# A change to a kernel

A Trainium2 kernel in Tile. Each change is traced through the code before it is run; then its result is given, and at the end why.

## The inputs

From the reference program:

~~~python
D_MODEL = 1024
BATCH = 1
SEQ = 1024
DEPTH = 2
DEC_BATCH = 8
DEC_SEQ = 1
PAST_LEN = 8192
PAGE_SIZE = 128
N_MIXERS = 2
N_LRU = (DEPTH + 1) // 2
N_CMOD = DEPTH // 2
D_RNN = D_MODEL
N_RG_BLOCKS = 4
RG_BLOCK = D_RNN // N_RG_BLOCKS
RG_C = 8.0
LRU_CONV = 4
D_CONV = D_MODEL
CMOD_CONV = 31
D_FF = 3 * D_MODEL
FFN_CONV = 3
N_MEM = 256
XA_HEADS = 4
XA_HEAD_DIM = D_MODEL // XA_HEADS
EPS = 1e-6
kernel_name = "hybrid_rglru_conformer_convffn_step"
_first_inputs = setup_inputs
_narrow_inputs = setup_inputs
~~~

The reference program's inputs, by name, type and shape:

~~~text
x_prompt: float32 [1, 1024, 1024]
x_sample: float32 [8, 1, 1024]
state_lru_h: float32 [1, 8, 1024]
state_lru_conv: float32 [1, 8, 3, 1024]
state_cmod_conv: float32 [1, 8, 30, 1024]
state_ffn_conv: float32 [2, 8, 2, 3072]
cache_mem_k: float32 [2, 8, 256, 4, 256]
cache_mem_v: float32 [2, 8, 256, 4, 256]
mem_prompt: float32 [1, 256, 1024]
norm_mix: float32 [2, 1024]
norm_xa: float32 [2, 1024]
norm_ffn: float32 [2, 1024]
norm_final: float32 [1024]
lru_w_in: float32 [1, 1024, 2048]
lru_conv_w: float32 [1, 4, 1024]
lru_conv_b: float32 [1, 1024]
lru_wa: float32 [1, 4, 256, 256]
lru_ba: float32 [1, 1024]
lru_wx: float32 [1, 4, 256, 256]
lru_bx: float32 [1, 1024]
lru_lambda: float32 [1, 1024]
lru_w_out: float32 [1, 1024, 1024]
cm_w_pw1: float32 [1, 1024, 2048]
cm_b_pw1: float32 [1, 2048]
cm_dw_w: float32 [1, 31, 1024]
cm_dw_b: float32 [1, 1024]
cm_ln_g: float32 [1, 1024]
cm_ln_b: float32 [1, 1024]
cm_w_pw2: float32 [1, 1024, 1024]
mem_norm: float32 [2, 1024]
xa_w_q: float32 [2, 1024, 1024]
xa_w_kv: float32 [2, 1024, 2048]
xa_w_o: float32 [2, 1024, 1024]
ffn_w_up: float32 [2, 1024, 6144]
ffn_conv_w: float32 [2, 3, 3072]
ffn_conv_b: float32 [2, 3072]
ffn_w_down: float32 [2, 3072, 1024]
~~~

## The kernel

This version passes the check below. Parts that the changes do not touch are left out, as marked.

~~~python
from contextlib import ExitStack
import concourse.bass as bass
import concourse.tile as tile
from concourse import mybir
from concourse.masks import make_identity
from concourse._compat import with_exitstack
F32 = mybir.dt.float32
F32R = mybir.dt.float32r
AF = mybir.ActivationFunctionType
ALU = mybir.AluOpType
AX = mybir.AxisListType
PSUM = bass.MemoryType.PSUM
P = 128
D = 1024
KD = 8
NP = 1024
NS = 8
T = NP + NS
CH = 344
NCH = 3
NMEM = 256
# ... lines 22 to 26 left out
GS = 4
# ... lines 28 to 39 left out
WK = (0, 1, 2)
LAST = (0, 392, 776, 1032)
NSLOT = 38
NRAW = 3
NPART = 3
LOOK = 2
# ... lines 46 to 55 left out
):
    nc = tc.nc
    ctx.enter_context(tc.manual_schedule())
    V, S, G, PE = nc.vector, nc.scalar, nc.gpsimd, nc.tensor
    cp = ctx.enter_context(tc.tile_pool(name="cp", bufs=1))
    sp = ctx.enter_context(tc.tile_pool(name="sp", bufs=NSLOT))
    wp = ctx.enter_context(tc.tile_pool(name="wp", bufs=1))
# ... lines 63 to 72 left out
    def slot(name, shape=None, dt=F32):
        return sp.tile(shape or [P, T], dt, tag="s", name=nm(name))
# ... lines 75 to 82 left out
    def mmt():
        return banks["pool"].tile([P, NCH, 512], F32, tag="mm", name=nm("mm"))
    def qmt():
        return banks["pool"].tile([P, 2, 512], F32, tag="qm", name=nm("qm"))
    def aux():
        return pa.tile([P, 512], F32, tag="aux", name=nm("aux"))
    def v3(t):
        return t.rearrange("p (c t) -> p c t", c=NCH)
    def act(out, in_, func=AF.Copy, **kw):
        return S.activation(out=out, in_=in_, func=func, **kw)
    def tt(e, out, a, b, op):
        return e.tensor_tensor(out=out, in0=a, in1=b, op=op)
    def stt(out, a, sc, b, op0=ALU.mult, op1=ALU.add, **kw):
        return V.scalar_tensor_tensor(out=out, in0=a, scalar=sc, in1=b, op0=op0, op1=op1, **kw)
# ... lines 97 to 103 left out
    V.tensor_reduce(out=diag, in_=ident.rearrange("p (t c) -> p c t", t=4), axis=AX.X, op=ALU.add)
    zero = const([P, 32], "zero")
    G.memset(zero, 0.0)
    ones = const([P, P], "ones")
    G.memset(ones, 1.0)
    ones_mean = const([P, P], "ones_mean")
    G.memset(ones_mean, 1.0 / D)
    eps_t = const([P, 1], "eps_t")
    G.memset(eps_t, EPS)
    first = const([P, 1], "first")
    def part_tiles(name, shape=None):
        return (slot(name + "h", shape, F32R), slot(name + "l", shape, F32R))
    def split(parts, src, scale=None):
        h, l = parts
        if scale is None:
            act(h, src)
            tt(V, l, src, f32(h), ALU.subtract)
        else:
            act(h, src, scale=scale)
            stt(l, src, scale, f32(h), ALU.mult, ALU.subtract)
    def parts_of(name, src, e=None):
        h, l = part_tiles(name, list(src.shape))
        act(h, src)
        tt(e or V, l, src, f32(h), ALU.subtract)
        return (h, l)
    order = []
    def w_cols(key, src, nk=KD, n=P):
        order.append((key, [P, nk, n], src))
    def w_kvs(l):
        for cc in range(4):
            for kp in range(4):
                w_cols(("kv", l, cc, kp), w_kv[l, kp, cc], 2, 512)
    LRU_ORDER = ["r0", "r1", "r2", "r3", "g0", "r4", "r5", "g1", "r6", "r7", "g2", "b0", "b1", "b2",
                 "g3", "b3", "b4", "b5", "b6", "b7"]
    w_kvs(0)
    for o in LRU_ORDER:
        i = int(o[1])
        if o[0] == "g":
            order.append((("gates", i), [P, 2, 2, 256], w_gate[i]))
        else:
            w_cols(o, w_in[0, i + (8 if o[0] == "r" else 0)])
    for m in range(KD):
        w_cols(("lout", m), w_lout[0, m])
    def w_attn(l):
        for nme, w in (("q", w_q), ("o", w_o)):
            for m in range(KD):
# ... lines 150 to 157 stand in the diff
    w_attn(0)
    w_ffn(0)
    for j in JS:
        w_cols(("pw1", 8 + j), w_pw1[0, 8 + j])
        w_cols(("pw1", j), w_pw1[0, j])
    w_kvs(1)
    for m in range(KD):
        w_cols(("pw2", m), w_pw2[0, m])
    w_attn(1)
    w_ffn(1)
    wstate = {"cur": 0, "raw": 0, "made": 0, "low": 0, "skew": 0, "eng": V, "lim": len(order)}
    wraw, wmade = [], []
    class W:
        def __init__(self, shape):
            self.n = shape[1] // 2
            half = [shape[0], self.n, *shape[2:]]
            self.h = [wp.tile(half, F32R, tag="wh", name=nm("wh"), bufs=2 * NPART) for _ in range(2)]
            self.l = [wp.tile(half, F32R, tag="wl", name=nm("wl"), bufs=2 * NPART) for _ in range(2)]
        def __getitem__(self, part):
            t = (self.h, self.l)[part]
            return lambda k: t[k // self.n][:, k % self.n]
    def load_raw(n):
        while wstate["raw"] < min(n, len(order)):
            key, shape, src = order[wstate["raw"]]
            t = wp.tile(shape, F32, tag="w", name=nm("w"), bufs=NRAW)
            nc.sync.dma_start(out=t, in_=src)
            wraw.append(t)
            wstate["raw"] += 1
    def prep(n):
        while wstate["made"] < min(wstate["cur"] + n, wstate["lim"]):
            i = wstate["made"]
            load_raw(i + 1 + RAHEAD)
            w = W(order[i][1])
            for j in range(2):
                act(w.h[j], wraw[i][:, j * w.n:(j + 1) * w.n])
            wmade.append(w)
            wstate["made"] += 1
        prep_low(n)
    def prep_low(n):
        while wstate["low"] < min(wstate["made"], wstate["cur"] + max(n - wstate["skew"], 1)):
            i = wstate["low"]
            w = wmade[i]
            for j in range(2):
                tt(wstate["eng"], w.l[j], wraw[i][:, j * w.n:(j + 1) * w.n], f32(w.h[j]), ALU.subtract)
            wraw[i] = None
            wstate["low"] += 1
    def getw(key, look=LOOK):
        i = wstate["cur"]
        assert order[i][0] == key, (order[i][0], key)
        prep(1 + look)
        wstate["cur"] += 1
        return wmade[i]
# ... lines 210 to 215 left out
    def mms(ps, w, xs, ks, chunks, hooks=None, first=0, last=None, passes=(0, 1, 2)):
        last = len(xs) - 1 if last is None else last
# ... lines 218 to 226 left out
    def step(ps, w, xs, hooks=None):
        mms(ps, w, xs, range(len(xs)), range(NCH), hooks)
# ... lines 229 to 231 left out
        for key, n in rows:
# ... lines 233 to 238 left out
    def ca(key, m, i=0, n=1):
        return colA[:, m, offA[key] + i:offA[key] + i + n]
    def cb_(key, m, i=0, n=1):
        return colB[:, m, offB[key] + i:offB[key] + i + n]
# ... lines 243 to 245 left out
    S.dma_start(out=colM, in_=cols_m)
# ... lines 247 to 259 left out
    def mem_stats():
# ... lines 261 to 264 left out
        acc = slot("macc", [P, NMEM])
        V.tensor_reduce(out=acc, in_=sq[0].rearrange("p k t -> p t k"), axis=AX.X, op=ALU.add)
# ... lines 267 to 276 left out
    def kv_start(l, mem):
# ... lines 278 to 281 left out
        def half(hf):
# ... lines 283 to 290 left out
    def kv_cols(kv, cc, hooks=()):
        ps = mmt()
# ... lines 293 to 303 left out
        dst = kv.t[cc // 2]
# ... lines 305 to 328 left out
    def kv_head(l, h):
        raw = slot("kvraw", [P, D])
# ... lines 331 to 333 left out
    def norm_tile(st, m, xm, g):
# ... lines 335 to 343 left out
        parts = part_tiles("xg")
        split(parts, xm, g)
        return parts
    class Rms:
        def __init__(self, *accs):
            self.accs = accs
            self.t = slot("rstd")
        def part(self, c):
            cols = slice(c * CH, (c + 1) * CH)
            a = aux()
            for i, acc in enumerate(self.accs):
                PE.matmul(a[:, 0:CH], ones_mean, acc[:, cols], start=(i == 0), stop=(i == len(self.accs) - 1))
            act(self.t[:, cols], a[:, 0:CH], AF.Sqrt, bias=eps_t)
            V.reciprocal(out=self.t[:, cols], in_=self.t[:, cols])
    def lead(st, todo, hooks={}):
        r = Rms(st["acc"])
        held = None
        for i, ((key, xs), fin) in enumerate(todo):
            ps = mmt()
            w = getw(key)
            hk = {k: list(v) for k, v in hooks.get(i, {}).items()}
            if i == 1:
                for c in range(NCH):
                    hk.setdefault(WK[c], []).insert(0, lambda c=c: r.part(c))
            step(ps, w, xs, hk)
            if i == 0:
                held = (ps, fin)
                continue
            if i == 1:
                held[1](held[0], r.t)
            fin(ps, r.t)
            pump(2 if i < len(todo) - 1 else 0)
        return r.t
    xd = [x_cols] + [dram([KD, P, T], f"xd{i}") for i in range(1, 5)]
    def spill(i, m, xm):
        S.dma_start(out=xd[i][m], in_=xm)
    def reload(i, m):
        t = slot("x")
        nc.sync.dma_start(out=t, in_=xd[i][m])
        return t
    HT = T // 2
    HC = HT // 2
    def qprod(acc, w, x, first, last):
        n = 2 * len(x[0])
        for k in range(n):
            for i, (wi, xi) in enumerate(PASSES):
                for c in range(2):
                    PE.matmul(
                        acc[:, c, 0:HC], w[wi][:, k, :], x[xi][k // 2][:, k % 2, c * HC:(c + 1) * HC],
                        start=first and k == 0 and i == 0, stop=last and k == n - 1 and i == len(PASSES) - 1,
                        skip_group_check=True)
    def hv(t):
        return t.rearrange("p (c t) -> p c t", c=2)
    class Quarters:
        def __init__(self):
            self.y = {}
            self.t = {}
            self.ops = {n: ([None, None], [None, None]) for n in ("b11", "t1", "t2", "b21", "t3", "b22", "t4")}
        def tile(self, m, xm, g):
            for hf in range(2):
# ... lines 404 to 417 stand in the diff
        def high(self, n, i):
            h, l = self.ops[n]
            h[i], l[i] = part_tiles(n, [P, 2, HT])
            act(h[i], self.src(n, i))
        def low(self, n, i):
# ... lines 423 to 467 stand in the diff
            n = 2 * len(self.pairs)
            for key in ("cur", "made", "low"):
                wstate[key] = self.base + n
            wmade.extend([None] * (self.base + n - len(wmade)))
            wstate["lim"] = len(order) if not limits else limits.pop(0)
    st = {}
    xg = []
    def x_tile(m):
        xg.append(norm_tile(st, m, xt[m], ca("mix", m, 0)))
    ms = []
    kv_cols(kv0, 0, [lambda: (x_load(), ms.append(mem_stats())), x_load, lambda: (x_load(), ms[0]())])
    kv_cols(kv0, 1, [lambda: (x_tile(0), x_load(), x_load()), lambda: (x_tile(1), x_load()),
                     lambda: (x_tile(2), x_load()), x_load])
    load_b()
    kt = kv_kt(kv0)
# ... lines 483 to 489 left out
    act(sc_[:, 1, :], sc_[:, 0, :], AF.Exp, scale=-1.0)
    V.tensor_scalar(out=sc_[:, 2, :], in0=sc_[:, 1, :], scalar1=1.0, scalar2=None, op0=ALU.add)
    act(sc_[:, 3, :], sc_[:, 2, :], AF.Ln)
    V.tensor_scalar(out=sc_[:, 4, :], in0=sc_[:, 2, :], scalar1=-1.0, scalar2=None, op0=ALU.add)
    tt(V, sc_[:, 4, :], sc_[:, 1, :], sc_[:, 4, :], ALU.subtract)
    V.reciprocal(out=sc_[:, 5, :], in_=sc_[:, 2, :])
    tt(V, sc_[:, 4, :], sc_[:, 4, :], sc_[:, 5, :], ALU.mult)
    tt(V, sc_[:, 3, :], sc_[:, 3, :], sc_[:, 4, :], ALU.add)
    V.tensor_scalar(out=sc_[:, 5, :], in0=lam, scalar1=-1.0, scalar2=0.0, op0=ALU.mult, op1=ALU.max)
    tt(V, sc_[:, 3, :], sc_[:, 3, :], sc_[:, 5, :], ALU.add)
    V.tensor_scalar(out=c8[:, 0, :], in0=sc_[:, 3, :], scalar1=8.0, scalar2=None, op0=ALU.mult)
    V.tensor_scalar(out=c8[:, 1, :], in0=sc_[:, 3, :], scalar1=-8.0, scalar2=None, op0=ALU.mult)
    lru_s = const([P, KD, NS], "lru_s")
    tmp = slot("tmp", [P, KD, NS, 3])
    tt(V, tmp, colA[:, :, offA["stc"]:offA["stc"] + 24].rearrange("p m (b t) -> p m b t", t=3),
       bc(colA[:, :, offA["cw"]:offA["cw"] + 3], 2, [P, KD, NS, 3]), ALU.mult)
    V.tensor_reduce(out=lru_s, in_=tmp, axis=AX.X, op=ALU.add)
    lstash = const([P, KD, 20], "lstash")
    xl, sgm, yl = {}, {}, {}
    def conv_taps(out, src, taps, n):
        for s_, w in taps:
            stt(out[:, s_:n], src[:, 0:n - s_], w, out[:, s_:n])
    late = []
    def flush():
        while late:
            late.pop(0)()
    def rec_fin(j):
        def fin(ps, rstd, mid=None):
            r = slot("rec")
            tt(V, v3(r), ps[:, :, 0:CH], v3(rstd), ALU.mult)
            if mid:
                mid()
            V.tensor_copy(lstash[:, j, 0:11], r[:, NP - 3:T])
            c = slot("cv")
            V.tensor_scalar(out=c, in0=r, scalar1=ca("cw", j, 3), scalar2=ca("cb", j), op0=ALU.mult, op1=ALU.add)
            conv_taps(c, r, [(1, ca("cw", j, 2)), (2, ca("cw", j, 1)), (3, ca("cw", j, 0))], NP)
            tt(V, c[:, NP:T], c[:, NP:T], lru_s[:, j, :], ALU.add)
            late.append(lambda: xl.update({j: parts_of("xl", c)}))
        return fin
    def gate_hooks(b):
        w = getw(("gates", b), look=0)
        hk = {}
# ... lines 532 to 542 left out
    def lru_chain(b):
        js = (2 * b, 2 * b + 1)
        a, a2 = {}, {}
        def one():
            for j in js:
# ... lines 548 to 551 left out
                th = sgm[(0, j)]
# ... lines 553 to 556 left out
        def two():
            for j in js:
                th = sgm[(0, j)]
# ... lines 560 to 562 left out
        def three():
            for j in js:
                u = sgm[(1, j)]
                tt(V, u, u, sgm[(0, j)], ALU.mult)
            for j in js:
                u, y = sgm[(1, j)], yl[j]
                V.tensor_tensor_scan(out=y[:, 0:NP], data0=a[j][:, 0:NP], data1=u[:, 0:NP], initial=0.0,
                                     op0=ALU.mult, op1=ALU.add)
                tt(V, y[:, NP:T], a[j][:, NP:T], ca("sth", j, 0, NS), ALU.mult)
                tt(V, y[:, NP:T], y[:, NP:T], u[:, NP:T], ALU.add)
                V.tensor_copy(lstash[:, j, 11:20], y[:, NP - 1:T])
        return [one, two, three]
    op = {}
    def gate_fin(j):
        def fin(ps, rstd, mid=None):
            g = slot("gate")
            tt(V, v3(g), ps[:, :, 0:CH], v3(rstd), ALU.mult)
            if mid:
                mid()
            act(g, g, AF.Gelu_apprx_tanh)
            def rest():
                tt(V, g, g, yl[j], ALU.mult)
                op[j] = parts_of("op", g)
            late.append(rest)
        return fin
    wstate["skew"] = 1
    rstd = lead(st, [(("r0", xg), rec_fin(0)), (("r1", xg), rec_fin(1))])
    o = [n for n in LRU_ORDER[2:]]
    pieces = []
    while o:
        n = o.pop(0)
        w = getw(n)
        hk, blk = None, None
        if o and o[0][0] == "g":
            blk = int(o.pop(0)[1])
            hk = gate_hooks(blk)
        if len(pieces) == 1:
            hk = hk or {}
            hk.setdefault(0, []).append(pieces.pop(0))
        ps = mmt()
        step(ps, w, xg, hk)
        prep(1 + LOOK)
        def mid():
            flush()
            if pieces:
                pieces.pop(0)()
            if blk is not None:
                pieces.extend(lru_chain(blk))
# ... lines 611 to 617 stand in the diff
        if pair:
            done = [mmt(), mmt()]
            w = [getw(key + (0,), look=1), getw(key + (1,), look=0)]
            for k in range(KD):
                pair(k)
                if k == PQ:
                    prep(1)
                for n in ((0, 2), (1,)):
# ... lines 626 to 632 stand in the diff
                step(ps, getw(key + (m,)), ops, hooks.get(m))
            xm = xs[m]
            tt(V, v3(xm), ps[:, :, 0:CH], v3(xm), ALU.add)
            if quarters:
                quarters.tile(m, xm, g(m))
                norm_tile(st, m, xm, None)
            else:
                xg.append(norm_tile(st, m, xm, g(m)))
# ... lines 641 to 653 stand in the diff
    def cols_to_rows(stash, n, name):
        r = slot(name, [n, D])
        for g in range(2):
            a = aux()
            for i in range(4):
                PE.transpose(a[0:n, i * P:(i + 1) * P], stash[:, 4 * g + i, :], ident)
            act(r[:, g * 512:(g + 1) * 512], a[0:n, :])
        return r
    def lru_states():
        r = cols_to_rows(lstash, 20, "lrows")
        G.dma_start(out=o_lru_conv_p[0, 0], in_=r[0:3, :])
        G.dma_start(out=o_lru_conv_s[0, :, 2, :], in_=r[3:11, :])
# ... lines 666 to 674 stand in the diff
        osm = small("osm", [P, KD, NS])
        class Head:
            def __init__(self, h):
                self.h = h
                self.raw = kv_head(l, h)
                self.mx, self.p, self.PT, self.x2 = {}, {}, {}, {}
            def KVh(self):
                self.kv = part_tiles("kvp", [P, D])
                act(self.kv[0], self.raw)
            def KVl(self):
                tt(V, self.kv[1], self.raw, f32(self.kv[0]), ALU.subtract)
            def S(self, i):
                a = aux()
                for t in range(2):
                    c0 = (2 * i + t) * P
                    for n, (qi, ki) in enumerate(PASSES):
# ... lines 691 to 697 left out
                V.tensor_scalar(out=mx[:, 1, :], in0=mx[:, 0, :], scalar1=-ISQ, scalar2=None, op0=ALU.mult)
# ... lines 699 to 701 left out
                for t in range(2):
                    act(p[:, t, :], av[:, t, :], AF.Exp, scale=ISQ, bias=mx[:, 1, t:t + 1],
                        accum_out=mx[:, 2, t:t + 1])
            def N(self, i, e=G):
                mx, p = self.mx.pop(i), self.p[i]
                V.reciprocal(out=mx[:, 3, :], in_=mx[:, 2, :])
                for t in range(2):
                    e.tensor_scalar(out=p[:, t, :], in0=p[:, t, :], scalar1=mx[:, 3, t:t + 1], scalar2=0.0,
                                    op0=ALU.mult, op1=ALU.add)
            def T(self, i):
                if i % 2 == 0:
                    self.PT[i // 2] = part_tiles("PT", [P, 2, 512])
                p = self.p.pop(i)
# ... lines 715 to 726 left out
                    o[m] = slot("of", [P, NP]) if spilled else part_tiles("o")
# ... lines 728 to 813 left out
        def q_fin(m):
            def fin(ps, rstd):
                t = slot("qf")
                tt(V, v3(t), ps[:, :, 0:CH], v3(rstd), ALU.mult)
                q8[m] = small("q8", [P, NS])
                V.tensor_copy(q8[m], t[:, NP:T])
                hi, lo = q[m] = part_tiles("q")
                act(hi, t)
                if m % 2 and m > 1:
                    H[m // 2].KVl()
                tt(V, lo, t, f32(hi), ALU.subtract)
            return fin
        H = {}
# ... lines 827 to 832 left out
        def hooksA(h):
            f = H[h]
            hk = {2: [lambda: f.S(0)], 3: [lambda: f.S(1)], 4: [lambda: f.N(0), lambda: f.S(2)],
                  5: [lambda: f.N(1), lambda: f.T(0), lambda: f.X2k(0)], 6: [lambda: f.S(3), lambda: f.N(2)],
                  7: [lambda: f.T(1), lambda: f.N(3)]}
            if h >= 1:
                e = H[h - 1]
                hk = merge({2: [e.X3]}, hk, {5: [e.X5a]})
            return hk
        def hooksB(h):
            f = H[h]
            hk = {0: [lambda: H.update({h + 1: Head(h + 1)})], 1: [f.X1, lambda: f.X2q(0)], 2: [lambda: f.T(2)],
# ... lines 845 to 848 left out
            if h >= 1:
                e = H[h - 1]
                hk = merge({3: [e.X4]}, hk, {5: [e.X5b], 6: [e.X6]})
# ... lines 852 to 856 left out
        held = None
        for m in range(KD):
# ... lines 859 to 861 left out
            hk = {}
            if h >= 0:
                pk = {PK[m % 2]: [lambda: prep(LOOK)]}
                hk = merge(hooksA(h), pk) if m % 2 == 0 else merge(pk, hooksB(h))
            if m == 1:
                hk = {3: [lambda: H.update({0: Head(0)})], 7: [lambda: H[0].KVh(), lambda: H[0].KVl()]}
                hk = merge({WK[c]: [lambda c=c: r.part(c)] for c in range(NCH)}, hk)
# ... lines 869 to 876 left out
        raws = [slot("oraw") for m in range(4)]
# ... lines 878 to 882 left out
        def o_lo(m):
            h, lo = o[m]
# ... lines 885 to 891 left out
        ps0 = mmt()
        w0 = getw(("o", l, 0), look=0)
        ops = [o.get(m) for m in range(KD)]
        e.Vp(1, 1)
        run(ps0, w0, 4)
        ps1 = mmt()
# ... lines 898 to 913 left out
        f.N(0, V)
        e.X3()
        o_hi(2)
        f.S(2)
        o_lo(2)
        f.N(1, V)
        run(ps0, w0, 0)
        f.T(0)
        run(ps1, w1, 0)
        f.S(3)
        run(ps0, w0, 1)
        f.N(2, V)
        f.T(1)
        o_hi(3)
        run(ps1, w1, 1)
# ... lines 929 to 932 left out
        run(ps0, w0, 2)
        f.N(3, V)
        f.T(2)
        f.X2b(0, 1)
        f.Vp(1, 0)
        run(ps1, w1, 2)
        f.T(3)
# ... lines 940 to 942 left out
        run(ps0, w0, 3)
        f.Vp(0, 1)
        f.X3()
        run(ps1, w1, 3)
        e.X6()
        f.Vp(1, 1)
        prep(LOOK - 1)
        ops = [o[m] for m in range(KD)]
        run(ps0, w0, 6)
        f.X4()
        run(ps1, w1, 6)
        run(ps0, w0, 7)
        f.X5b()
        run(ps1, w1, 7)
        f.X6()
        for m in range(KD):
            d = [x_[:, NP:T] for x_ in o[m]]
            V.tensor_copy(d[0], osm[:, m, :])
# ... lines 961 to 967 stand in the diff
    def ffn_states_load():
        sin["F"] = slot("colF", [P, KD, 96])
        nc.sync.dma_start(out=sin["F"], in_=cols_f)
    def ffn_states_in():
        colF = sin["F"]
        for l in range(2):
            prod = slot("prod", [P, KD, NS, 3])
            for t in range(2):
                s = colF[:, :, l * 48:(l + 1) * 48].rearrange("p m (b t h) -> p m b t h", t=2, h=3)[:, :, :, t, :]
                w = colB[:, :, offB["fw"] + l * 9 + t * 3:offB["fw"] + l * 9 + t * 3 + 3]
                d = ffn_s[:, l] if t == 0 else prod
                tt(V, d, s, bc(w, 2, [P, KD, NS, 3]), ALU.mult)
# ... lines 980 to 1098 stand in the diff
                last_down(l, a, x)
                return
            for m in range(KD):
                ps = mmt()
                if m % 2 == 0:
# ... lines 1104 to 1123 stand in the diff
        return nst, nxg, x
    def last_down(l, a, x):
        w = []
        prep_low(len(order))
        for m2 in range(4):
            i = wstate["cur"]
            wstate["cur"] += 1
            if i < len(wmade):
                w.append(wmade[i])
                continue
            load_raw(i + 1)
            wd = part_tiles("wd", [P, GS, 256])
            split(wd, wraw[i])
            parts = [lambda k, t=t: t[:, k, :] for t in wd]
            w.append(parts)
            wmade.append(parts)
            wstate["made"] += 1
            wstate["low"] += 1
        turn = [0]
        def bank():
            turn[0] += 1
            return aux() if turn[0] % 2 else mmt()[:, 0, :]
        def norm(r, n, acc, xs, gs):
            rs = slot("rs", [P, n])
            def stats():
                sm = bank()
                PE.matmul(sm[:, 0:n], ones_mean, acc, start=True, stop=True)
                act(rs, sm[:, 0:n], AF.Sqrt, bias=eps_t)
            def out(m):
                xm = xs[m]
                tt(G if m in gs else V, xm, xm, rs, ALU.mult)
                (nc.sync, S)[m % 2].dma_start(out=y_cols[m, :, r], in_=xm)
            return [stats, lambda: V.reciprocal(out=rs, in_=rs)] + [lambda m=m: out(m) for m in range(KD)]
        todo = []
        for c in range(NCH):
            r = slice(LAST[c], LAST[c + 1])
            n = LAST[c + 1] - LAST[c]
            acc = slot("acc", [P, n])
            q = None
            xs = []
            def part(ps, m, ks):
                for k in ks:
                    for i, (wi, xi) in enumerate(PASSES):
                        PE.matmul(ps[:, 0:n], w[m // 2][wi](k)[:, (m % 2) * P:(m % 2 + 1) * P], a[k][xi][:, r],
                                  start=(k == 0 and i == 0), stop=(k == GS - 1 and i == len(PASSES) - 1))
# ... lines 1169 to 1199 left out
    def ffn_states_out(l, ths=range(3)):
        for th in ths:
            r = slot("frows", [10, D])
            for g in range(2):
                a = aux()
                for i in range(4):
                    PE.transpose(a[0:10, i * P:(i + 1) * P], fstash[:, th * KD + 4 * g + i, :], ident)
                act(r[:, g * 512:(g + 1) * 512], a[0:10, :])
            G.dma_start(out=o_ffn_p[l, 0, :, th * D:(th + 1) * D], in_=r[0:2, :])
            G.dma_start(out=o_ffn_s[l, :, 1, th * D:(th + 1) * D], in_=r[2:10, :])
            if th == 2:
                G.dma_start(out=o_ffn_s[l, :, 0, :], in_=state_ffn_conv[l, :, 1, :])
    cm_s = const([P, KD, NS], "cm_s")
    tapc = const([P, KD - NVT, 32], "tapc")
    G.dma_start(out=tapc, in_=taps_[:, NVT:])
# ... lines 1215 to 1223 left out
        V.tensor_reduce(out=cm_s[:, :, hf * 4:(hf + 1) * 4], in_=pc, axis=AX.X, op=ALU.add)
    st, xg = attention(0, st, xg, lambda m: cb_("ffn", m, 0), 1, 2,
                       {2: {0: [ffn_states_load], 4: [lru_states]}, 3: {4: [ffn_states_in]}})
    st, xg, _ = ffn(0, st, xg, lambda m: ca("mix", m, 1), 2, 3,
# ... lines 1228 to 1235 left out
        def start():
            act(cc[j], g, AF.Identity, scale=cb_("dw", j, 30), bias=cb_("dwb", j))
            tt(V, cc[j][:, NP:T], cc[j][:, NP:T], cm_s[:, j, :], ALU.add)
# ... lines 1239 to 1256 left out
    def taps_in(j):
        tap_x[j] = []
        for g in range(4):
            tap_x[j].append(slot("tx"))
            b = gd[j][32 * g:32 * g + 32, :]
            src = bass.AP(b.tensor, b.offset + 21, [[1, 4], [32 + NP, 32], [1, T]])
            G.dma_start(out=tap_x[j][g], in_=src)
    def taps(j, c):
# ... lines 1265 to 1267 left out
        for q in range(8):
            lo = max(0, 4 * q - 8) if c == 0 else 0
# ... lines 1270 to 1279 left out
    def b_fin(j):
        def fin(ps, rstd):
            sg = sgs[j] = slot("sg")
            tt(V, v3(sg), ps[:, :, 0:CH], v3(rstd), ALU.mult)
            act(sg, sg, AF.Sigmoid, bias=cb_("cmb", j, 1))
            dve_work(DW[0])
        return fin
    def a_fin(j):
        def fin(ps, rstd):
            g = slot("glu")
            tt(V, v3(g), ps[:, :, 0:CH], v3(rstd), ALU.mult)
            stt(g, g, cb_("cmb", j, 0), sgs.pop(j), ALU.add, ALU.mult)
            V.tensor_copy(cstash[:, j, :], g[:, NP - 30:T])
            if j < NVT:
                chain(j, g)
            else:
                taps_out(j, g)
            dve_work(DW[0])
# ... lines 1298 to 1309 left out
        G.dma_start(out=o_cm_p[0, 0], in_=r[0:30, :])
        G.dma_start(out=o_cm_s[0, :, 29, :], in_=r[30:38, :])
        G.dma_start(out=o_cm_s[0, :, 0:29, :], in_=state_cmod_conv[0, :, 1:30, :])
# ... lines 1313 to 1368 left out
    def ahead(*fs):
        def run():
            prep(1 + LOOK)
            for f in fs:
                f()
        return run
# ... lines 1375 to 1388 left out
    st, xg = out_proj(("pw2",), z, lambda m: cb_("xa", m, 1), 3, 4, pair=lambda k: z_step(k + 4))
    cm_states_out()
    st, xg = attention(1, st, xg, lambda m: cb_("ffn", m, 1), 4, 1)
# ... lines 1392 to 1400 left out
def _lay_out(i):
# ... lines 1402 to 1413 left out
    out = dict(
# ... lines 1415 to 1429 left out
        w_up=blocks(w["ffn_w_up"], 8, P), w_down=blocks(w["ffn_w_down"], GS, 256),
# ... lines 1431 to 1436 left out
def kernel(**inputs):
# ... lines 1438 to 1442 left out
    for name, a in _lay_out(inputs).items():
        arrays[f"in_{name}_dram"] = a
        args.append(nc.dram_tensor(f"in_{name}_dram", a.shape, mybir.dt.from_np(a.dtype), kind="ExternalInput").ap())
    for i, shape in enumerate(_OUTS):
        args.append(nc.dram_tensor(f"out_{i}_dram", shape, F32, kind="ExternalOutput").ap())
# ... lines 1448 to 1451 left out
~~~

## The check

Each version is built for the chip and then run in the instruction-level simulator with its race detector on. The run must end, and the outputs must be finite and agree with the reference within bounds. A version can fail by a data race, a semaphore race, a deadlock, NaN or inf, wrong values, a read of memory that it has not written, or a refusal by the build. The simulator fills memory that was never written with NaN and refuses most reads of bytes that still belong to an earlier tile. Tile gives a tile its slot at its first write; tiles of one tag take their slots in the order in which the code first writes them, while other ready work may be reordered; a deadlock over slots is found when the kernel is built.

## Change 1, to the kernel above

~~~diff
--- before.py
+++ after.py
@@ -150,8 +150,8 @@
                 w_cols((nme, l, m), w[l, 0, m])
     def w_ffn(l):
         for t in range(24):
+            w_cols(("up", l, 24 + t), w_up[l, 0, 24 + t])
             w_cols(("up", l, t), w_up[l, 0, t])
-            w_cols(("up", l, 24 + t), w_up[l, 0, 24 + t])
         for gi in range(24 // GS):
             for m2 in range(4):
                 w_cols(("dn", l, gi, m2), w_down[l, gi, m2], GS, 256)
@@ -404,14 +404,14 @@
                 if m % 2 == 0:
                     self.y[(m // 2, hf)] = slot("y", [P, 2, HT])
                 act(self.y[(m // 2, hf)][:, m % 2, :], xm[:, hf * HT:(hf + 1) * HT], scale=g)
-        def sum(self, n, i, e):
+        def sum(self, n, i):
             y, t = self.y, self.t
-            a, b = {"t1": (y.get((i, 1)), y.get((i, 0))),
-                    "t2": (y.get((i + 2, 1)), t.get(("t1", i))),
-                    "t3": (y.get((i + 2, 1)), y.get((i, 1))),
-                    "t4": (y.get((i + 2, 0)), t.get(("t2", i)))}[n]
-            t[(n, i)] = slot(n, [P, 2, HT])
-            tt(e, t[(n, i)], a, b, ALU.subtract)
+            a, b, into = {"t1": (y.get((i, 1)), y.get((i, 0)), None),
+                          "t2": (y.get((i + 2, 1)), t.get(("t1", i)), t.get(("t1", i))),
+                          "t3": (y.get((i + 2, 1)), y.get((i, 1)), y.get((i, 1))),
+                          "t4": (y.get((i + 2, 0)), t.get(("t2", i)), y.get((i + 2, 0)))}[n]
+            t[(n, i)] = slot(n, [P, 2, HT]) if into is None else into
+            tt(V, t[(n, i)], a, b, ALU.subtract)
         def src(self, n, i):
             where = {"b11": (i, 0), "b21": (i + 2, 0), "b22": (i + 2, 1)}
             return self.y[where[n]] if n in where else self.t[(n, i)]
@@ -423,45 +423,65 @@
             h, l = self.ops[n]
             tt(V, l[i], self.src(n, i), f32(h[i]), ALU.subtract)
         def split(self, n, i):
+            if n[0] == "t":
+                self.sum(n, i)
             self.high(n, i)
             self.low(n, i)
-    QP = (("a", "b11"), ("c", "t1"), ("b", "t2"), ("a", "b21"), ("b", "t3"), ("c", "b22"), ("b", "t4"))
-    NQ = len(QP)
+    QP = {"P1": ("a", "b11", True, False), "P6": ("b", "t2", True, False), "P2": ("a", "b21", False, True),
+          "P7": ("b", "t3", False, False), "P5": ("c", "t1", True, False), "P4": ("b", "t4", False, True),
+          "P3": ("c", "b22", False, True)}
+    QFIRST = ((0, "P1"), (0, "P5"), (1, "P1"), (0, "P2"), (1, "P2"), (0, "P6"), (1, "P6"), (0, "P7"), (1, "P7"),
+              (0, "P4"), (0, "P3"), (1, "P4"), (1, "P5"), (2, "P1"), (1, "P3"))
+    def qsequence(npair):
+        return list(QFIRST) + [(p, n) for p in range(2, npair) for n in QP if (p, n) != (2, "P1")]
     class QWeights:
-        def __init__(self, pairs):
-            self.base = wstate["cur"]
-            for p, (k0, k1) in enumerate(pairs):
-                assert (order[self.base + 2 * p][0], order[self.base + 2 * p + 1][0]) == (k0, k1)
-            self.pairs = pairs
-            self.sums = {}
-            self.made = {}
+        SUM = {"P5": 1, "P6": 2, "P7": 3, "P3": 4}
+        def __init__(self, pairs, seq):
+            self.pairs, self.seq = pairs, seq
+            self.sums, self.made, self.slots = {}, {}, {}
+        def start(self, base):
+            self.base = base
+            for p, (k0, k1) in enumerate(self.pairs):
+                assert (order[base + 2 * p][0], order[base + 2 * p + 1][0]) == (k1, k0)
         def raws(self, p):
             load_raw(self.base + 2 * p + 2)
-            a, b = wraw[self.base + 2 * p:self.base + 2 * p + 2]
+            b, a = wraw[self.base + 2 * p:self.base + 2 * p + 2]
             return a[:, 0:4, :], a[:, 4:8, :], b[:, 0:4, :], b[:, 4:8, :]
         def sum(self, p, n):
-            if p >= len(self.pairs):
+            if (p, n) in self.sums:
                 return
+            if n == 2 or n == 4:
+                self.sum(p, {2: 1, 4: 2}[n])
             a11, a12, a21, a22 = self.raws(p)
-            if n % 2 == 1:
-                t = slot("ws", [P, 2, 4, P])
-                self.sums[(p, n)], self.sums[(p, n + 1)] = t[:, 0], t[:, 1]
+            half = (p, n > 2)
+            if half not in self.slots:
+                self.slots[half] = slot("ws", [P, 2, 4, P])
+            t = self.sums[(p, n)] = self.slots[half][:, (n - 1) % 2]
             a, b, op = {1: (a21, a22, ALU.add), 2: (self.sums.get((p, 1)), a11, ALU.subtract),
                         3: (a11, a21, ALU.subtract), 4: (a12, self.sums.get((p, 2)), ALU.subtract)}[n]
-            tt(G, self.sums[(p, n)], a, b, op)
+            tt(V, t, a, b, op)
+        def ahead(self, n, first=False):
+            if n < len(self.seq):
+                p, name = self.seq[n]
+                k = self.SUM.get(name)
+                if first and k == 2:
+                    self.sum(p, 1)
+                elif k and not first:
+                    self.sum(p, k)
         def src(self, n):
-            p, j = divmod(n, NQ)
+            p, name = self.seq[n]
+            if name in self.SUM:
+                self.sum(p, self.SUM[name])
+                return self.sums[(p, self.SUM[name])]
             a11, a12, a21, a22 = self.raws(p)
-            if j in (0, 3, 6):
-                return (a11, a12, a22)[j // 3]
-            return self.sums[(p, {1: 1, 2: 2, 4: 3, 5: 4}[j])]
+            return {"P1": a11, "P2": a12, "P4": a22}[name]
         def high(self, n):
-            if n < NQ * len(self.pairs):
+            if n < len(self.seq):
                 w = self.made[n] = (wp.tile([P, 4, P], F32R, tag="wh", name=nm("wh"), bufs=2 * NPART),
                                     wp.tile([P, 4, P], F32R, tag="wl", name=nm("wl"), bufs=2 * NPART))
                 act(w[0], self.src(n))
         def low(self, n):
-            if n < NQ * len(self.pairs):
+            if n < len(self.seq):
                 w = self.made[n]
                 tt(V, w[1], self.src(n), f32(w[0]), ALU.subtract)
         def close(self):
@@ -611,7 +631,7 @@
                 pieces.pop(0)()
         (rec_fin if n[0] == "r" else gate_fin)(int(n[1]))(ps, rstd, mid)
     flush()
-    def out_proj(key, ops, g, src, dst, done=(), hooks={}, pair=None, quarters=None):
+    def out_proj(key, ops, g, src, dst, done=(), hooks={}, pair=None, quarters=None, qw=None):
         st = {}
         xg = []
         xs = [reload(src, 0), reload(src, 1)]
@@ -626,7 +646,7 @@
                     for m in range(2):
                         mms(done[m], w[m], ops, [k], range(NCH), last=KD - 1 if n == (1,) else KD, passes=n)
         for m in range(KD):
-            if m < len(done):
+            if m < len(done) and done[m] is not None:
                 ps = done[m]
             else:
                 ps = mmt()
@@ -641,13 +661,19 @@
             spill(dst, m, xm)
             if m + 2 < KD:
                 xs.append(reload(src, m + 2))
-            if quarters and m in (3, 4, 5, 6):
-                i = (m - 3) % 2
-                if m < 5:
-                    quarters.split("b11", i)
-                    quarters.sum("t1", i, G)
-                else:
-                    quarters.split("t1", i)
+            if quarters and m in (1, 3):
+                quarters.split("b11", m // 2)
+            if quarters and m in (2, 4):
+                quarters.split("t1", m // 2 - 1)
+            if quarters and m == 6:
+                late = mmt()
+                step(late, getw(key + (7,)), ops, hooks.get(7))
+                done = [None] * 7 + [late]
+                for n in range(4):
+                    qw.high(n)
+                    qw.low(n)
+                quarters.split("b21", 0)
+                quarters.split("t2", 0)
         return st, quarters or xg
     wstate["skew"] = 0
     st, xg = out_proj(("lout",), [op[j] for j in range(8)], lambda m: cb_("xa", m, 0), 0, 1)
@@ -666,9 +692,12 @@
         G.dma_start(out=o_lru_h_p[0], in_=r[11:12, :])
         G.dma_start(out=o_lru_h_s[0], in_=r[12:20, :])
         G.dma_start(out=o_lru_conv_s[0, :, 0:2, :], in_=state_lru_conv[0, :, 1:3, :])
+    up_w = [QWeights([(("up", l, t), ("up", l, 24 + t)) for t in range(24)], qsequence(24)) for l in range(2)]
     pm = const([P, 2, NS, 32], "pm")
     G.memset(pm, 0.0)
     def attention(l, st, xg, g_next, src, dst, hooks=None):
+        qw = up_w[l]
+        qw.start(wstate["cur"] + 2 * KD)
         qd = dram([NS, NH, HD], f"qd{l}")
         od = dram([4, P, NP], f"od{l}")
         q, q8, o = {}, {}, {}
@@ -961,7 +990,7 @@
             tt(V, d[1], osm[:, m, :], f32(d[0]), ALU.subtract)
         mms(ps0, w0, ops, range(KD), (2,))
         mms(ps1, w1, ops, range(KD), (2,))
-        return out_proj(("o", l), ops, g_next, src, dst, [ps0, ps1], hooks or {}, quarters=Quarters())
+        return out_proj(("o", l), ops, g_next, src, dst, [ps0, ps1], hooks or {}, quarters=Quarters(), qw=qw)
     fstash = const([P, 24, 10], "fstash")
     ffn_s = const([P, 2, KD, NS, 3], "ffn_s")
     sin = {}
@@ -980,119 +1009,105 @@
             tt(V, ffn_s[:, l], ffn_s[:, l], prod, ALU.add)
     ad = [dram([24, P, T], f"ad{l}") for l in range(2)]
     def ffn(l, st, q, g_next, src, dst, hooks={}):
-        npair = 24
-        qw = QWeights([(("up", l, t), ("up", l, 24 + t)) for t in range(npair)])
+        npair, ngrp = 24, 24 // GS
+        qw, seq = up_w[l], qsequence(24)
         use_banks("qm")
-        acc, es, gs, us, cs = {}, {}, {}, {}, {}
-        r = []
+        acc, es, gs, us, cs, left = {}, {}, {}, {}, {}, {}
         lo, hi = slice(0, HT), slice(HT, T)
         def qv(t):
             return t[:, :, 0:HC]
         def taps_of(p):
             return [cb_("fw", p % KD, l * 9 + tap * 3 + p // KD) for tap in range(3)]
-        def evac(p, s):
-            A = acc
-            if s == 0:
-                es[p] = slot("e", [P, 2, HT])
-                act(hv(es[p][:, 0, :]), qv(A["a"]))
-            elif s == 1:
-                act(hv(es[p][:, 1, :]), qv(A["c"]))
-            elif s == 2:
+        def evac(p, n):
+            ps = qv(acc[(p, QP[n][0])])
+            if n == "P1":
+                es[p] = slot("e", [P, HT])
+                act(hv(es[p]), ps)
+            elif n == "P6":
                 gs[p] = slot("g")
-                tt(V, hv(gs[p][:, hi]), qv(A["b"]), hv(es[p][:, 0, :]), ALU.add)
-            elif s == 3:
-                tt(V, hv(gs[p][:, lo]), qv(A["a"]), hv(r[0].t[:, lo]), ALU.mult)
-            elif s == 4:
+                tt(V, hv(gs[p][:, hi]), ps, hv(es[p]), ALU.add)
+            elif n == "P2":
+                if p not in gs:
+                    gs[p] = slot("g")
+                act(hv(gs[p][:, lo]), ps)
+            elif n == "P7":
                 us[p] = slot("u")
-                tt(V, hv(us[p][:, hi]), qv(A["b"]), hv(es[p][:, 0, :]), ALU.add)
-                tt(G, us[p][:, hi], us[p][:, hi], es[p][:, 1, :], ALU.add)
-            elif s == 5:
-                tt(V, hv(gs[p][:, hi]), qv(A["c"]), hv(gs[p][:, hi]), ALU.add)
-            elif s == 6:
-                tt(G, gs[p][:, hi], gs[p][:, hi], r[0].t[:, hi], ALU.mult)
-                tt(V, hv(us[p][:, lo]), qv(A["b"]), hv(es.pop(p)[:, 0, :]), ALU.add)
-        def conv(p, s):
-            if p < 0 or p >= npair:
-                return
-            th, jj = p // KD, p % KD
-            if s == 1:
-                G.tensor_copy(fstash[:, p, :], gs[p][:, NP - 2:T])
-                cs[p] = slot("c")
-                act(cs[p], gs[p], AF.Identity, scale=taps_of(p)[2], bias=cb_("fb", jj, l * 3 + th))
-            elif s == 2:
-                conv_taps(cs[p], gs[p], [(1, taps_of(p)[1])], NP)
-            elif s == 3:
-                conv_taps(cs[p], gs.pop(p), [(2, taps_of(p)[0])], NP)
-                tt(V, cs[p][:, NP:T], cs[p][:, NP:T], ffn_s[:, l, jj, :, th], ALU.add)
-                act(cs[p], cs[p], AF.Gelu_apprx_tanh)
-            elif s == 5:
-                tt(G, cs[p], cs[p], r[0].t, ALU.mult)
-            elif s == 7:
-                tt(V, cs[p], cs[p], us.pop(p), ALU.mult)
-            elif s == 9:
-                S.dma_start(out=ad[l][p], in_=cs.pop(p))
-        first = {0: [lambda: [q.split("t2", i) for i in range(2)]],
-                 1: [lambda: [q.split("b21", i) for i in range(2)]],
-                 2: [lambda: [q.split("t3", i) for i in range(2)]],
-                 3: [lambda: [q.split("b22", i) for i in range(2)]],
-                 4: [lambda: [q.split("t4", i) for i in range(2)]]}
-        for n in range(5):
-            if n in (1, 2, 4, 5):
-                qw.sum(0, {1: 1, 2: 2, 4: 3, 5: 4}[n])
-            qw.high(n)
-            if n < 4:
-                qw.low(n)
-        for i in range(2):
-            q.sum("t2", i, V)
-            q.sum("t4", i, G)
-            q.sum("t3", i, G)
-        qw.sum(0, 4)
-        for f in first[0]:
-            f()
-        x, raw, parts = [], {}, {}
+                tt(V, hv(us[p][:, hi]), ps, hv(es[p]), ALU.add)
+                if p in left:
+                    left.pop(p)()
+            elif n == "P5":
+                def fin():
+                    tt(V, hv(us[p][:, hi]), ps, hv(us[p][:, hi]), ALU.add)
+                if p in us:
+                    fin()
+                else:
+                    left[p] = fin
+            elif n == "P4":
+                tt(V, hv(us[p][:, lo]), ps, hv(es.pop(p)), ALU.add)
+            elif n == "P3":
+                tt(V, hv(gs[p][:, hi]), ps, hv(gs[p][:, hi]), ALU.add)
+        whole = {p: i for i, (p, n) in enumerate(seq) if n == "P3"}
+        def conv(i):
+            for p in range(npair):
+                th, jj, k = p // KD, p % KD, i - whole[p]
+                if k == 1:
+                    tt(V, gs[p], gs[p], r.t, ALU.mult)
+                elif k == 2:
+                    G.tensor_copy(fstash[:, p, :], gs[p][:, NP - 2:T])
+                    cs[p] = slot("c")
+                    act(cs[p], gs[p], AF.Identity, scale=taps_of(p)[2], bias=cb_("fb", jj, l * 3 + th))
+                elif k == 3:
+                    conv_taps(cs[p], gs[p], [(1, taps_of(p)[1])], NP)
+                elif k == 4:
+                    conv_taps(cs[p], gs.pop(p), [(2, taps_of(p)[0])], NP)
+                    tt(V, cs[p][:, NP:T], cs[p][:, NP:T], ffn_s[:, l, jj, :, th], ALU.add)
+                    act(cs[p], cs[p], AF.Gelu_apprx_tanh)
+                elif k == 6:
+                    tt(V, us[p], us[p], cs.pop(p), ALU.mult)
+                elif k == 7 and p >= npair - GS:
+                    tt(V, us[p], us[p], r.t, ALU.mult)
+                elif k == 8:
+                    S.dma_start(out=ad[l][p], in_=us.pop(p))
+        beside = {0: [("b21", 1), ("t2", 1)], 1: [("t3", 0)], 2: [("t3", 1)], 3: [("t4", 0)], 4: [("t4", 1)],
+                  5: [("b22", 0)], 6: [("b22", 1)]}
+        x, z, raw, parts = [], [], {}, {}
         def a_load(t):
             raw[t] = slot("ar")
             nc.sync.dma_start(out=raw[t], in_=ad[l][t])
         def a_parts(t):
             parts[t] = parts_of("act", raw.pop(t))
-        for p in range(npair):
-            for s in range(NQ):
-                N = NQ * p + s
-                where, moving = QP[s]
-                if s < 3:
-                    acc[where] = qmt()
-                qprod(acc[where], qw.made.pop(N), q.ops[moving], s < 3, s in (3, 5, 6))
-                if p == 0 and s == 2:
-                    r.append(Rms(st["acc"]))
-                    for c in range(NCH):
-                        r[0].part(c)
-                qw.high(N + 5)
-                qw.low(N + 4)
+        r = Rms(st["acc"])
+        end = len(seq) - len(QP)
+        qw.high(4)
+        for i, (p, n) in enumerate(seq):
+            where, moving, first, last = QP[n]
+            if first:
+                acc[(p, where)] = qmt()
+            qprod(acc[(p, where)], qw.made.pop(i), q.ops[moving], first, last)
+            if i in (8, 9, 10):
+                r.part(i - 8)
+            qw.high(i + 5)
+            qw.low(i + 4)
+            s = i - end
+            if s == 0:
+                qw.close()
+                a_load(0)
+                a_load(1)
+            elif s > 0:
                 if s in (1, 2, 4, 5):
-                    qw.sum(p + 1, {1: 1, 2: 2, 4: 3, 5: 4}[s])
-                conv(p - 1, s)
-                conv(p - 2, s + 7)
-                evac(p, s)
-                if p == 0 and s + 1 in first:
-                    for f in first[s + 1]:
-                        f()
-                if p == npair - 1:
-                    if s == 1:
-                        qw.close()
-                        a_load(0)
-                        a_load(1)
-                    elif s >= 2:
-                        if s < 4:
-                            a_load(s)
-                        if s < 6:
-                            a_parts(s - 2)
-                        if s > 4:
-                            prep(s - 4)
+                    a_parts({1: 0, 2: 1, 4: 2, 5: 3}[s])
+                if s in (2, 3):
+                    a_load(s)
+                if s > 3:
+                    prep(s - 3)
+            conv(i)
+            evac(p, n)
+            qw.ahead(i + 7, True)
+            qw.ahead(i + 6)
+            for f in beside.get(i, ()):
+                q.split(*f)
         use_banks("mm")
-        for m in range(KD):
-            x.append(reload(src, m))
         nst, nxg = {}, []
-        ngrp = 24 // GS
         for gi in range(ngrp):
             a = [parts.pop(t) for t in range(gi * GS, gi * GS + GS)]
             if gi == ngrp - 1 and g_next is None:
@@ -1104,20 +1119,29 @@
                     w = getw(("dn", l, gi, m // 2))
                 c0 = (m % 2) * P
                 hk = hooks.get(m) if gi == ngrp - 1 else None
-                if 1 < gi < 5 and m == 4:
-                    hk = {2: [lambda: ffn_states_out(l, [gi - 2])]}
+                if 0 < gi < 4 and m == 4:
+                    hk = {2: [lambda: ffn_states_out(l, [gi - 1])]}
                 step(ps, [lambda k, f=w[n]: f(k)[:, c0:c0 + P] for n in range(2)], a, hk)
-                if gi == 0:
-                    conv(npair - 1, m)
-                    conv(npair - 2, m + 7)
-                elif gi == 1:
-                    conv(npair - 1, m + 8)
+                conv(len(seq) + gi * KD + m)
                 if gi + 1 < ngrp:
                     if m < GS:
                         a_load((gi + 1) * GS + m)
                     if 1 <= m <= GS:
                         a_parts((gi + 1) * GS + m - 1)
-                tt(V, v3(x[m]), ps[:, :, 0:CH], v3(x[m]), ALU.add)
+                if gi == 0:
+                    z.append(slot("z"))
+                    act(v3(z[m]), ps[:, :, 0:CH])
+                    continue
+                if gi == ngrp - 2:
+                    x.append(reload(src, m))
+                d = z if gi < ngrp - 1 else x
+                tt(V, v3(d[m]), ps[:, :, 0:CH], v3(d[m]), ALU.add)
+                if gi == ngrp - 2:
+                    tt(G, z[m], z[m], r.t, ALU.mult)
+                    if m > 0:
+                        tt(V, x[m - 1], x[m - 1], z[m - 1], ALU.add)
+                    if m == KD - 1:
+                        tt(V, x[m], x[m], z[m], ALU.add)
                 if gi == ngrp - 1:
                     nxg.append(norm_tile(nst, m, x[m], g_next(m)))
                     spill(dst, m, x[m])
~~~

### Trace

1. Hunks in order.
 - `w_ffn`: order of the up weights is swapped, ("up", l, 24+t) before ("up", l, t). This feeds pool tag "w" (raw, bufs NRAW).
 - `Quarters.sum`: t2, t3 and t4 go in place into t1's, y(i,1)'s and y(i+2,0)'s tiles. All on `V`. `split` calls `sum`.
 - `QP`, `QFIRST`, `qsequence`, `QWeights`: products are named and reordered, the first two pairs interleaved. Touches tags "w", "wh", "wl" and the "s" slots named "ws".
 - `out_proj`: at m == 6 the matmul of m = 7 is issued early and four stationary parts are prepared. `done` may hold None.
 - `attention`: `up_w` is built once, and `qw.start(wstate["cur"] + 2 * KD)` sets its base.
 - `ffn`: accumulators keyed by (p, where), new evacuation, `conv` by index, rstd moved behind the down projection, and `z` tiles added.

2. Algebra of the products. Sums are s1 = a21+a22, s2 = s1-a11, s3 = a11-a21, s4 = a12-s2. Moving parts are t1 = B12-B11, t2 = B22-t1, t3 = B22-B12, t4 = B21-t2.
 Bank "a" holds P1 then P1+P2. Bank "b" holds P6, P6+P7, P6+P7+P4. Bank "c" holds P5, P5+P3.
 `es` = P1. Gate hi = P6+P1, then plus P5+P3 at P3. u hi = P6+P7+P1 plus P5. u lo = P6+P7+P4+P1. These are the four wanted quarters. For pair 0, P5 (index 1) comes before P7 (index 7); `left[p] = fin` defers the read of "c" to P7, ahead of P3 at index 10. Algebra closes.

3. In-place sums. t2 overwrites t1's tile. The t1 parts are made at m = 2 and m = 4, while t2(0) is split at m == 6 and t2(1) after index 0, so t1 has been read before. t3 overwrites y(i,1), whose other reader is t1, already done. t4 overwrites y(i+2,0), whose reader b21 is split earlier: b21(0) at m == 6, b21(1) in `beside[0]`, t4 at 3 and 4. Closes.

4. rstd algebra. Gates are multiplied by r.t at k == 1, before the convolution. u is not, except for pairs 20 to 23 at k == 7. Groups 0 to 4 (pairs 0 to 19) gather in `z`, multiplied by r.t at gi == 4, then added to x. A per-column factor commutes with the down projection. Closes.

5. Base index. At `attention` the cursor stands at the first "q" block; 8 q plus 8 o blocks give `2 * KD` = 16. In `start`, order[base + 2p] must be k1 = ("up", l, 24+t), which the swapped `w_ffn` gives. The assert holds.

6. Raw tiles at m == 6. `load_raw` allocates `wp.tile(shape, F32, tag="w", name=nm("w"), bufs=NRAW)` with `NRAW = 3`, which no hunk alters. Is three enough for the interleaving?
 `for n in range(4): qw.high(n); qw.low(n)` walks (0,P1), (0,P5), (1,P1), (0,P2).
 - n = 0: `raws(0)` loads to base+2, giving raws b0 (24+0) and a0 (0). P1 reads a0[:, 0:4].
 - n = 1: `sum(0, 1)` reads b0 into a "ws" slot.
 - n = 2: `raws(1)` loads to base+4, giving b1 (24+1) and then a1 (1). (1,P1) reads a11 of pair 1, which is a1[:, 0:4].
 - n = 3: (0,P2) reads a12 of pair 0, a0[:, 4:8].
 Thus b0, a0 and b1 fill the three slots, and a1 is the fourth raw.

7. Which of the three can be released before a1's first write?
 - b0: read by s3 for (0,P7) at index 7, and by (0,P4) at index 9, whose source is `"P4": a22`. `high(9)` is issued at i = 4 in `ffn`.
 - a0: read by high(3) and low(3), then by s2, s3 and s4 (s4 = a12 - s2, for index 10).
 - b1: its first readers are the sums of pair 1, for (1,P6) at index 6.
 All three have later readers in program order. A tile's release depends on all its accessors, so none is free when a1's DMA wants a slot.

8. Could those later readers run first and free a slot? `high(2)` is `act(w[0], self.src(n))` with a1 as its input, so it waits for a1's DMA. It makes the first write of a "wh" tile. `high(3)` and `high(9)` write later "wh" tiles, and tiles of one tag get their first writes in code order, so neither may pass high(2). That holds back a0 (high(3)) and b0 (high(9)). For b1, the first consuming conversion `high(6)` is likewise later in "wh", and b1's last reader is `high(11)` for (1,P4).
 `tc.manual_schedule()` also keeps each engine's instructions in the order written, so acts written after high(2) on ScalarE wait too.
 The cycle: DMA of a1 needs a slot; the slot needs high(9) (b0), or high(3) and later (a0), or high(11) (b1); each needs high(2); high(2) needs the DMA of a1.

9. Does the load order rescue it? With a1 loaded before b1, index 2 would need only three raws. The swapped `w_ffn` puts ("up", l, 25) ahead of ("up", l, 1), and `b, a = wraw[...]` with `load_raw` in list order keeps b1 first. Earlier raws of "o" blocks are not among the counted three; they only come before them. The cycle stands independent of left-out lines such as RAHEAD, since loading further ahead only adds tiles.

10. "s" slots near m == 6, briefly: 16 o parts, y about 6, b11 4, t1 sums and parts 6, x 2, acc 1, about 35 of 38. The early step for m = 7 is the last reader of the 16 o parts, so the following b21, t2 and "ws" tiles have room. No second cycle appears here.

11. qm accumulators: (0,a), (0,c), (1,a) open first; (0,b) at index 5 can follow (0,a), closed at index 3, and (1,b) follows (1,a), closed at index 4. Three live at once. The depth of "qm" is in left-out lines, so no finding.

12. Evacuation of gs for pair 0. P2 stands at index 3 and P6 at index 5. P2 runs `if p not in gs: gs[p] = slot("g")` and fills lo. Then P6 runs `gs[p] = slot("g")` with no condition, replacing the tile and writing only hi. At k == 1, `tt(V, gs[p], gs[p], r.t, ALU.mult)` reads the whole new tile, whose lo half nobody wrote. Pair 1 (P2 at 4, P6 at 6) does the same. Pairs from 2 on run P6 before P2 and are sound. This would be an unwritten read when the simulator runs.

13. Weighing. Two faults are certain. The raw-slot cycle of steps 6 to 9 is in slot allocation and is found when the kernel is built, already in the first attention's output projection. The unwritten half of step 12 is met only in a run, later, in the ffn. The forecast is a deadlock over the "w" slots at build, with the unwritten read behind it.

Verdict before the run: it deadlocks (chance of passing: 2 in 100).

### Result

The version deadlocked.

~~~text
DeadlockException: Deadlock detected!
Tile w_837_5956 (needed by I-5957, InstDMACopy from kernel.py::183) is waiting for a slot of tag 'w' of pool 'wp' (bufs=3); all of that tag's slots are held by w_816_5694, w_830_5942, w_836_5954.
If the tiles on a line above must be live at the same time, raise bufs= for their tag or give some of them another tag.
  line 1472, in kernel: with tile.TileContext(nc) as tc:
~~~

## Trying a fix

Steps 6 to 9 found this: `w_816`, `w_830` and `w_836` are b0, a0 and b1, and `w_837` is a1, refused a fourth slot of `bufs=3`. A repair must finish every a0 reader before `raws(1)`; step 12's tile needs its guard too.

~~~diff
--- before.py
+++ after.py
@@ -670,5 +670,8 @@
                 step(late, getw(key + (7,)), ops, hooks.get(7))
                 done = [None] * 7 + [late]
-                for n in range(4):
+                for n in (0, 1, 3, 2):
+                    if n == 2:
+                        qw.sum(0, 3)
+                        qw.sum(0, 4)
                     qw.high(n)
                     qw.low(n)
@@ -1025,5 +1028,6 @@
                 act(hv(es[p]), ps)
             elif n == "P6":
-                gs[p] = slot("g")
+                if p not in gs:
+                    gs[p] = slot("g")
                 tt(V, hv(gs[p][:, hi]), ps, hv(es[p]), ALU.add)
             elif n == "P2":
@@ -1085,6 +1089,6 @@
                 acc[(p, where)] = qmt()
             qprod(acc[(p, where)], qw.made.pop(i), q.ops[moving], first, last)
-            if i in (8, 9, 10):
-                r.part(i - 8)
+            if i in (5, 6, 7):
+                r.part(i - 5)
             qw.high(i + 5)
             qw.low(i + 4)
@@ -1103,6 +1107,6 @@
             conv(i)
             evac(p, n)
+            qw.ahead(i + 6)
             qw.ahead(i + 7, True)
-            qw.ahead(i + 6)
             for f in beside.get(i, ()):
                 q.split(*f)
~~~

Conversion 3 and the three remaining sums free a0 before a1 loads; product order stays. The guard keeps both gate halves in one tile. At i = 8 the "s" tag would likely need 39 of 38 slots: 28 parts, acc, rstd, two each of u, g and e, three ws. Earlier rstd parts and the swapped `ahead` calls should hold it to 37. Left-out holders of "s" slots, or further hidden faults, remain the risk. Chance of passing: 72 in 100.

The patched version passed the check.

The run confirms that all four hunks together pass; the patched version was not run on a chip. The patch cures the fault. It converts (1, "P1") after (0, "P2"), still in the same output projection, and holds pair 0's second "ws" slot sooner. The cause's "must finish every a0 reader" is too strong: the printed `NRAW` is another place, if space allows. The count of 39 guesses at left-out lines; no run tested the guard, the moved `r.part` or the swapped `ahead` calls alone.

## Why change 1 failed

The rule that decides the case is the check's: tiles of one tag are first written in the order of the code. With `NRAW = 3` from the code, at least one of the three slots must come free without a "wh" conversion that comes after the one waiting for the load. Here all three depended on such a conversion; in the patched version a0's slot does not.

Before the change `QP` walked one pair at a time. When `sum(p + 1, 1)` loaded the next pair, only the second raw of pair p still had a reader, its last half for the seventh product, and that reader needed no new raw. Three slots held it and the next pair.

On a chip. The build stops while the instructions are being ordered, so no program exists and nothing reaches a chip.

The trace in hindsight. Steps 6 to 8 decided it. Step 8 is false in "b1's last reader is `high(11)`": `low(11)` also calls `self.src(n)` on (1, "P4") and comes after it; the cycle stands. Against step 9's remark on loading a1 first, `raws(1)` would still ask for b1 as a fourth raw. Step 11 left the depth of "qm" open; the patched version keeps the order of the products and passes, so the depth is enough. Step 12's second fault, `gs[p] = slot("g")` replacing a half-written tile, was never met in a run; the patched version guards that line with `if p not in gs`.

To carry over. When a change interleaves the consumers of prefetched blocks, list the blocks loaded up to each consumer and their last readers, and check that some slot is released by work that does not itself come after a reader of the waiting load, whether by data, in another tag's first-write order or in an engine's written order under `tc.manual_schedule()`.
